# A change to a kernel

A Trainium2 kernel in Tile for eight cores. Each change is traced through the code before it is run; then its result is given, and at the end why.

## The inputs

From the reference program:

~~~python
D_MODEL = 2048
BATCH = 1
SEQ = 512
DEPTH = 1
D_MIX = D_MODEL
WIDTH_A = D_MIX // 2
WIDTH_B = D_MIX - WIDTH_A
CHUNK = 128
HEADS_A = 8
DH_A = WIDTH_A // HEADS_A
HEADS_B = 16
DH_B = WIDTH_B // HEADS_B
Q_BLOCK = 128
EPS = 1e-6
SPLIT_SIZES = (WIDTH_A, WIDTH_A, WIDTH_A, WIDTH_B, WIDTH_B, WIDTH_B, WIDTH_B, HEADS_B)
D_IN = sum(SPLIT_SIZES)
kernel_name = "hybrid_gmlp_forgetting_attn_block"
_drawn_inputs = setup_float32
def setup_float32(seed: int = 0) -> dict:
    key = jax.random.key(0)
    ks = jax.random.split(key, 16)
    f32 = jnp.float32
    nrm = lambda k, shape: jax.random.normal(k, shape, dtype=f32)
    row_scale = (1.0 / jnp.sqrt(jnp.arange(1, CHUNK + 1, dtype=f32)))[None, None, :, None]
    b_f = jnp.linspace(1.0, 5.0, HEADS_B, dtype=f32)[None, :] + 0.1 * nrm(ks[11], (DEPTH, HEADS_B))
    return {
        "x": nrm(ks[0], (BATCH, SEQ, D_MODEL)),
        "c": nrm(ks[1], (BATCH, D_MODEL)),
        "norm_g": 1.0 + 0.1 * nrm(ks[2], (DEPTH, D_MODEL)),
        "w_ada": nrm(ks[3], (DEPTH, D_MODEL, 3 * D_MODEL)) * D_MODEL ** -0.5,
        "b_ada": 0.01 * nrm(ks[4], (DEPTH, 3 * D_MODEL)),
        "w_in": nrm(ks[5], (DEPTH, D_MODEL, D_IN)) * D_MODEL ** -0.5,
        "ln_v_g": 1.0 + 0.1 * nrm(ks[6], (DEPTH, WIDTH_A)),
        "ln_v_b": 0.01 * nrm(ks[7], (DEPTH, WIDTH_A)),
        "w_s": nrm(ks[8], (DEPTH, HEADS_A, CHUNK, CHUNK)) * row_scale,
        "b_s": 1.0 + 0.1 * nrm(ks[9], (DEPTH, HEADS_A, CHUNK)),
        "b_f": b_f,
        "w_out": nrm(ks[10], (DEPTH, D_MIX, D_MODEL)) * D_MIX ** -0.5,
        "final_g": 1.0 + 0.1 * nrm(ks[12], (D_MODEL,)),
    }
def setup_float32(seed=0):
    import zlib
    import numpy as np
    out = dict(_drawn_inputs(seed))
    spreads = {}
    factors = {'b_ada': 4.974, 'ln_v_b': 8.0}
    for name, (base, spread) in spreads.items():
        noise = np.random.default_rng([zlib.crc32(name.encode()), seed]).standard_normal(out[name].shape)
        drawn = base * np.exp(spread * noise) if base else spread * noise
        out[name] = __import__('jax').numpy.asarray(drawn.astype(out[name].dtype))
    for name, factor in factors.items():
        out[name] = (out[name] * factor).astype(out[name].dtype)
    return out
def setup_inputs():
    return {k: jnp.asarray(v).astype(jnp.bfloat16) for k, v in setup_float32(0).items()}
~~~

## The kernel

This version passes the check below.

~~~python
from contextlib import ExitStack
from concourse import mybir
import concourse.bass as bass
bf = mybir.dt.bfloat16
f32 = mybir.dt.float32
i32 = mybir.dt.int32
ACT = mybir.ActivationFunctionType
ALU = mybir.AluOpType
AX = mybir.AxisListType
ET = mybir.EngineType
PS = bass.MemoryType.PSUM
EPS = 1e-6
NEG = -1.0e30
def input_shard_spec():
    r = ("core_a", "core_b", "hbm")
    return {
        "c": (None, r),
        "w_ada": (None, r, None),
        "ln_v_g": (None, r),
        "ln_v_b": (None, r),
        "w_s": (None, r, None, None),
        "b_s": (None, r, None),
        "b_f": (None, r),
        "w_out": (None, None, r),
        "final_g": (r,),
    }
def kernel(tc, ins, outs):
    nc = tc.nc
    x, c, w_ada, b_ada, w_in = ins["x"], ins["c"], ins["w_ada"], ins["b_ada"], ins["w_in"]
    out = outs[0]
    V, S, T, G, D = nc.vector, nc.scalar, nc.tensor, nc.gpsimd, nc.sync
    dep = lambda a, b: tc.add_manual_dep(
        a.ins, b.ins.name, mybir.DependencyInfo(mybir.DependencyClass.Sync, mybir.DependencyReason.DATA), reason="order")
    with ExitStack() as es:
        sb = es.enter_context(tc.tile_pool(name="sb", bufs=1))
        rot = es.enter_context(tc.tile_pool(name="rot", bufs=2))
        rot3 = es.enter_context(tc.tile_pool(name="rot3", bufs=4))
        pz = es.enter_context(tc.tile_pool(name="pz", bufs=4, space=PS))
        pq = es.enter_context(tc.tile_pool(name="pq", bufs=2, space=PS))
        pt = es.enter_context(tc.tile_pool(name="pt", bufs=1, space=PS))
        pm = es.enter_context(tc.tile_pool(name="pm", bufs=1, space=PS))
        def t(shape, dt, name):
            return sb.tile(shape, dt, name=name)
        modr = [t([128, 9, 16], f32, f"modr{s}") for s in range(2)]
        xq = [t([128, 4, 8, 64], bf, f"xq{q}") for q in range(4)]
        str_ = t([128, 8, 8], f32, "statr")
        gr = t([128, 8, 2], f32, "gater")
        yr = [t([128, 8, 2, 128], bf, f"yr{i}") for i in range(4)]
        fr = [t([128, 8, 129], f32, f"fr{i}") for i in range(4)]
        ident = t([128, 128], bf, "ident")
        G.memset(ident[:], 0.0)
        G.affine_select(out=ident[:], in_=ident[:], compare_op=ALU.not_equal, fill=1.0, base=0,
                        pattern=[[-1, 128]], channel_multiplier=1)
        eps = t([128, 1], f32, "eps")
        G.memset(eps[:], EPS)
        ones = t([128, 128], f32, "ones")
        G.memset(ones[:], 1.0)
        triu = t([128, 128], f32, "triu")
        G.affine_select(out=triu[:], in_=ones[:], compare_op=ALU.is_ge, fill=0.0, base=0,
                        pattern=[[1, 128]], channel_multiplier=-1)
        mneg = t([128, 128], bf, "mneg")
        G.memset(mneg[:], 0.0)
        G.affine_select(out=mneg[:], in_=mneg[:], compare_op=ALU.is_ge, fill=NEG, base=0,
                        pattern=[[-1, 128]], channel_multiplier=1)
        idf = t([128, 128], f32, "idf")
        G.tensor_copy(out=idf[:], in_=ident[:])
        qka = t([128, 4, 2, 2, 68], bf, "qka")
        qa, ka = qka[:, :, 0], qka[:, :, 1]
        G.memset(qa, 8.0)
        scr = t([128, 4], f32, "scr")
        dummy = t([128, 512], bf, "dummy")
        G.memset(dummy[:], 0.0)
        es.enter_context(nc.allow_low_precision(reason="bf16 data path"))
        cc = es.enter_context(tc.collective(
            replica_groups=[list(range(8))],
            shared_outs=[*[b[:, 0:8] for b in modr]] + [b[:] for b in (*xq, str_, gr, *yr, *fr)], sems=16))
        sems = list(cc.sems)
        def bcast(o, i, **kw):
            s = sems.pop(0)
            n = cc.remote_dma_broadcast_einops(o, i, remote_sem=s, **kw)
            trig = cc.last_trigger
            cc.wait_inc(s, n, acquire=[o])
            return trig
        es.enter_context(tc.manual_schedule(engines={ET.PE, ET.Activation, ET.DVE, ET.SP}))
        chain = []
        def load(o, i, gate=4):
            d = D.dma_start(out=o, in_=i)
            if len(chain) >= gate:
                dep(d, chain[-gate])
            chain.append(d)
            return d
        pid = D.partition_id()
        xown = t([64, 2048], bf, "xown")
        D.dma_start(out=xown[:], in_=x[0, bass.ds(pid * 64, 64), :])
        cc2 = t([128, 2], bf, "cc2")
        pack = t([64, 128], bf, "pack")
        wada = [t([128, 2, 2, 1024], bf, f"wada{s}") for s in range(2)]
        wadg = t([128, 2, 2048], bf, "wadg")
        ada_src = w_ada[0, :, 0:4096].rearrange("(k p) (g h c) -> p h k g c", p=128, g=2, h=2)
        S.dma_start(out=wada[0][:, 0, 0], in_=ada_src[:, 0, 0, 0])
        S.dma_start(out=cc2[:], in_=c[0, :].rearrange("(k p) -> p k", p=128))
        S.dma_start(out=wada[0][:, 0, 1], in_=ada_src[:, 0, 0, 1])
        S.activation(out=scr[:, 0:1], in_=eps[:], func=ACT.Gelu)
        load(wada[0][:, 1], ada_src[:, 0, 1])
        D.dma_start(out=pack[0:48, :], in_=b_ada[0, :].rearrange("(k p) -> k p", p=128))
        D.dma_start(out=pack[48:64, :], in_=ins["norm_g"][0, :].rearrange("(k p) -> k p", p=128))
        bsT = t([128, 1], bf, "bsT")
        lng = t([128, 128], bf, "lng")
        lnb = t([128, 128], bf, "lnb")
        bfb = t([128, 2], bf, "bfb")
        wsn = t([128, 128], bf, "wsn")
        fgb = t([128, 256], bf, "fgb")
        w1 = t([128, 16, 386], bf, "w1")
        w2 = t([128, 16, 512], bf, "w2")
        wsrc = w_in[0, :, 0:7168].rearrange("(k p) (g c) -> p k g c", p=128, c=1024)[:, :, :, bass.ds(pid * 128, 128)]
        fsrc = w_in[0, :, bass.ds(pid * 2 + 7168, 2)].rearrange("(k p) c -> p k c", p=128)
        def ld1(k, n):
            for i, g in enumerate((1, 3, 4)):
                load(w1[:, k:k + n, i * 128:(i + 1) * 128], wsrc[:, k:k + n, g])
        def ld2(k, n):
            for i, g in enumerate((0, 2, 5, 6)):
                load(w2[:, k:k + n, i * 128:(i + 1) * 128], wsrc[:, k:k + n, g])
        load(w1[:, :, 384:386], fsrc)
        ld1(0, 4)
        la = load(wada[1][:, 0], ada_src[:, 1, 0])
        load(wada[1][:, 1], ada_src[:, 1, 1])
        D.dma_start(out=bfb[:], in_=ins["b_f"][0, :].unsqueeze(0).to_broadcast([128, 2]))
        ld1(4, 4)
        lb = chain[-3]
        ld1(8, 4)
        ld1(12, 4)
        nw2 = len(chain)
        ld2(0, 4)
        D.dma_start(out=wsn[:], in_=ins["w_s"][0, 0])
        D.dma_start(out=bsT[:], in_=ins["b_s"][0, 0, :].unsqueeze(1))
        ld2(4, 4)
        ld2(8, 4)
        load(wadg[:], w_ada[0, :, 4096:6144].rearrange("(k p) c -> p k c", p=128))
        ld2(12, 4)
        bgb = t([128, 256], bf, "bgb")
        wo = t([128, 16, 256], bf, "wo")
        xs = t([128, 4, 256], bf, "xs")
        D.dma_start(out=bgb[:], in_=b_ada[0, bass.ds(pid * 256 + 4096, 256)].unsqueeze(0).to_broadcast([128, 256]))
        D.dma_start(out=lng[:], in_=ins["ln_v_g"][0, :].unsqueeze(0).to_broadcast([128, 128]))
        D.dma_start(out=lnb[:], in_=ins["ln_v_b"][0, :].unsqueeze(0).to_broadcast([128, 128]))
        load(wo[:, 0:8], ins["w_out"][0, 0:1024].rearrange("(k p) c -> p k c", p=128))
        load(wo[:, 8:16], ins["w_out"][0, 1024:2048].rearrange("(k p) c -> p k c", p=128))
        load(xs[:], x[0, :, bass.ds(pid * 256, 256)].rearrange("(n p) c -> p n c", p=128))
        D.dma_start(out=fgb[:], in_=ins["final_g"][:].unsqueeze(0).to_broadcast([128, 256]))
        th = t([128, 2], f32, "th")
        ch = t([128, 2], f32, "ch")
        cO = t([128, 2], bf, "cO")
        S.activation(out=th[:], in_=cc2[:], func=ACT.Tanh, scale=0.5)
        V.tensor_scalar(out=ch[:], in0=cc2[:], scalar1=0.5, scalar2=None, op0=ALU.mult)
        V.scalar_tensor_tensor(out=cO[:], in0=th[:], scalar=1.0, in1=ch[:], op0=ALU.add, op1=ALU.mult)
        S.activation(out=scr[:, 1:2], in_=eps[:], func=ACT.Sqrt)
        xn = t([64, 2048], bf, "xn")
        sq = xn
        ssum = t([64, 2], f32, "ssum")
        rst = t([64, 1], f32, "rst")
        h0 = 1088
        S.activation(out=sq[:, 0:h0], in_=xown[:, 0:h0], func=ACT.Square, accum_out=ssum[:, 0:1])
        V.scalar_tensor_tensor(out=sq[:, h0:2048], in0=xown[:, h0:2048], scalar=1.0, in1=xown[:, h0:2048],
                               op0=ALU.mult, op1=ALU.mult, accum_out=ssum[:, 1:2])
        V.tensor_scalar(out=ssum[:, 1:2], in0=ssum[:, 1:2], scalar1=1.0 / 2048, scalar2=EPS, op0=ALU.mult, op1=ALU.add)
        S.activation(out=rst[:], in_=ssum[:, 0:1], func=ACT.Sqrt, scale=1.0 / 2048, bias=ssum[:, 1:2])
        V.reciprocal(out=rst[:], in_=rst[:])
        packT = t([128, 64], f32, "packT")
        ps = pt.tile([128, 64], bf, name="t")
        T.transpose(out=ps[:], in_=pack[:], identity=ident[0:64, 0:64])
        S.copy(out=packT[:], in_=ps[:])
        xnT = t([128, 16, 64], bf, "xnT")
        def own(q):
            V.tensor_scalar(out=xn[:, q * 512:(q + 1) * 512], in0=xown[:, q * 512:(q + 1) * 512],
                            scalar1=rst[:], scalar2=None, op0=ALU.mult)
            pp = pq.tile([128, 4, 64], bf, name="q")
            for k in range(4):
                T.transpose(out=pp[:, k, :], in_=xn[:, (q * 4 + k) * 128:(q * 4 + k + 1) * 128],
                            identity=ident[0:64, 0:64])
            return pp
        def own2(q, pp):
            tt = V.tensor_tensor(out=xnT[:, q * 4:(q + 1) * 4, :], in0=pp[:],
                            in1=packT[:, 48 + q * 4:52 + q * 4].unsqueeze(2).to_broadcast([128, 4, 64]), op=ALU.mult)
            return tt, bcast(xq[q][:], xnT[:, q * 4:(q + 1) * 4, :], repeat="R p k t -> S p k R t")
        hT = t([128, 16, 512], bf, "hT")
        asc = t([128, 2, 16], f32, "asc")
        for s in range(2):
            G.tensor_copy(out=modr[s][:, 8, 0:8], in_=packT[:, s * 8:8 + s * 8])
            G.tensor_scalar(out=modr[s][:, 8, 8:16], in0=packT[:, 16 + s * 8:24 + s * 8], scalar1=1.0, scalar2=None,
                            op0=ALU.add)
        def gemv(s):
            gp = pt.tile([128, 16], f32, name="t")
            for g in range(2):
                for j in range(8):
                    col = g * 8 + j
                    for kk in range(2):
                        T.matmul(out=gp[:, col:col + 1], lhsT=wada[s][:, kk, g, j * 128:(j + 1) * 128],
                                 rhs=cO[:, kk:kk + 1], start=(kk == 0), stop=(kk == 1))
            ms = t([128, 16], f32, f"ms{s}")
            cp = S.copy(out=ms[:], in_=gp[:])
            bcast(modr[s][:, 0:8], ms[:], repeat="R p f -> S p R f")
            return cp
        def coef(s):
            V.tensor_reduce(out=asc[:, s], in_=modr[s][:].rearrange("p r f -> p f r"), axis=AX.X, op=ALU.add)
        def make_h(k):
            V.tensor_scalar(out=hT[:, k, :], in0=xq[k // 4][:, k % 4].rearrange("p r t -> p (r t)"),
                            scalar1=asc[:, k // 8, 8 + k % 8:9 + k % 8], scalar2=asc[:, k // 8, k % 8:k % 8 + 1], op0=ALU.mult, op1=ALU.add)
        def warm(n):
            wz = pt.tile([128, 512], f32, name="t")
            for _ in range(n):
                T.matmul(out=wz[:], lhsT=ident[:], rhs=dummy[:], start=True, stop=True)
        gemv(0)
        p0 = own(0)
        dep(la, own2(0, p0)[0])
        p1_ = own(1)
        own2(1, p1_)
        p2_ = own(2)
        dep(own2(2, p2_)[1], la)
        p3_ = own(3)
        dep(own2(3, p3_)[1], lb)
        warm(3)
        coef(0)
        for k in range(8):
            make_h(k)
        z1 = [pz.tile([128, 512], f32, name="z") for _ in range(4)]
        def p1(k, n):
            T.matmul(out=z1[n][:, 0:386], lhsT=hT[:, k, n * 128:(n + 1) * 128], rhs=w1[:, k, :],
                     start=(k == 0), stop=(k == 15))
        for k in range(4):
            for n in range(4):
                p1(k, n)
        gemv(1)
        warm(6)
        for k in range(4, 8):
            for n in range(4):
                p1(k, n)
        coef(1)
        for k in range(8, 16):
            make_h(k)
        for k in range(8, 12):
            for n in range(4):
                p1(k, n)
        wsT = t([128, 128], bf, "wsT")
        ps = pt.tile([128, 128], bf, name="t")
        T.transpose(out=ps[:], in_=wsn[:], identity=ident[:])
        V.tensor_copy(out=wsT[:], in_=ps[:])
        G.affine_select(out=wsT[:], in_=wsT[:], compare_op=ALU.is_ge, fill=0.0, base=0,
                        pattern=[[1, 128]], channel_multiplier=-1)
        va = t([128, 4, 128], f32, "va")
        vb = t([128, 4, 128], bf, "vb")
        st = t([128, 8], f32, "st")
        vsq = t([128, 128], bf, "vsq")
        fz = t([128, 4, 2], f32, "fz")
        S.activation(out=scr[:, 0:1], in_=eps[:], func=ACT.Gelu)
        for n in range(4):
            for k in range(12, 16):
                p1(k, n)
            V.tensor_tensor(out=fz[:, n], in0=z1[n][:, 384:386], in1=bfb[:], op=ALU.add)
            S.activation(out=va[:, n], in_=z1[n][:, 0:128], func=ACT.Gelu, accum_out=st[:, n:n + 1])
            V.tensor_copy(out=qka[:, n, :, :, 0:64],
                          in_=z1[n][:, 128:384].rearrange("p (g h d) -> p g h d", g=2, h=2))
            S.activation(out=vsq[:], in_=va[:, n], func=ACT.Square, accum_out=st[:, 4 + n:5 + n])
        bcast(str_[:], st[:], repeat="R p f -> S p R f")
        z2 = {}
        def p2(k, n):
            if n not in z2:
                z2[n] = pz.tile([128, 512], f32, name="z")
            T.matmul(out=z2[n][:], lhsT=hT[:, k, n * 128:(n + 1) * 128], rhs=w2[:, k, :],
                     start=(k == 0), stop=(k == 15))
        def pair(*ks):
            for k in ks:
                p2(k, 0)
                p2(k, 1)
        fa = t([128, 8], f32, "fa")
        S.activation(out=fa[:], in_=fz[:].rearrange("p n h -> p (n h)"), func=ACT.Softplus, scale=-1.0)
        S.activation(out=scr[:, 1:2], in_=eps[:], func=ACT.Exp)
        qT = t([67, 2, 512], bf, "qT")
        kT = t([67, 2, 512], bf, "kT")
        def tr(src, h):
            ps = pt.tile([128, 512], bf, name="t")
            for n in range(4):
                T.transpose(out=ps[0:67, n * 128:(n + 1) * 128], in_=src[:, n, h, 0:67], identity=ident[:])
            if src is qa:
                V.tensor_scalar(out=qT[:, h, :], in0=ps[0:67, :], scalar1=0.125, scalar2=None, op0=ALU.mult)
            else:
                (S.copy if h else V.tensor_copy)(out=kT[:, h, :], in_=ps[0:67, :])
        pair(0, 1, 2)
        tr(qa, 0)
        pair(3)
        tr(qa, 1)
        Fp = pm.tile([128, 512], f32, name="m")
        T.matmul(out=Fp[:, 0:8], lhsT=triu[:], rhs=fa[:], start=True, stop=False, skip_group_check=True)
        for m in range(3):
            T.matmul(out=Fp[:, 2 * m + 2:8], lhsT=ones[:],
                     rhs=fa[:, 2 * m:2 * m + 2].unsqueeze(1).to_broadcast([128, 3 - m, 2]),
                     start=False, stop=(m == 2), skip_group_check=True)
        nF = t([128, 4, 2], f32, "nF")
        Fv = Fp[:, 0:8].rearrange("p (n h) -> p n h", h=2)
        V.tensor_copy(out=ka[:, :, :, 64], in_=Fv)
        V.tensor_tensor(out=nF[:], in0=Fv, in1=ka[:, :, :, 64], op=ALU.subtract)
        V.tensor_copy(out=ka[:, :, :, 65], in_=nF[:])
        V.tensor_tensor(out=ka[:, :, :, 66], in0=nF[:], in1=ka[:, :, :, 65], op=ALU.subtract)
        pair(4)
        tr(ka, 0)
        pair(5)
        tr(ka, 1)
        PT = {}
        rs = {}
        Pt = {}
        sbk = [pq.tile([128, 512], f32, name="q"), pq.tile([128, 512], f32, name="q")]
        def score(i):
            n, h = units[i]
            L = (n + 1) * 128
            sp = sbk[i % 4]
            T.matmul(out=sp[:, 0:L], lhsT=qT[:, h, n * 128:L], rhs=kT[:, h, 0:L], start=True, stop=False,
                     skip_group_check=True)
            T.matmul(out=sp[:, n * 128:L], lhsT=ident[:], rhs=mneg[:], start=False, stop=True,
                     skip_group_check=True)
            nm = t([128, 1], f32, f"nm{n}{h}")
            V.tensor_reduce(out=nm[:], in_=sp[:, 0:L], axis=AX.X, op=ALU.max, negate=True)
            P = Pt[n, h] = rot3.tile([128, 512], bf, name="P")
            r = rs[n, h] = t([128, 1], f32, f"rs{n}{h}")
            S.activation(out=P[:, 0:L], in_=sp[:, 0:L], func=ACT.Exp, bias=nm[:], accum_out=r[:])
        def ptr(i):
            n, h = units[i]
            L = (n + 1) * 128
            P, r = Pt[n, h], rs[n, h]
            ptp = (pm if i % 2 else pt).tile([128, 512], bf, name="m" if i % 2 else "t")
            for m in range(n + 1):
                T.transpose(out=ptp[:, m * 128:(m + 1) * 128], in_=P[:, m * 128:(m + 1) * 128], identity=ident[:])
            p = PT[n, h] = t([128, 512], bf, f"PT{n}{h}")
            (S.copy if h else V.tensor_copy)(out=p[:, 0:L], in_=ptp[:, 0:L])
            V.reciprocal(out=r[:], in_=r[:])
        units = [(n, h) for n in (3, 2, 1, 0) for h in range(2)]
        sr = t([128, 8], f32, "sr")
        mu = t([128, 4], f32, "mu")
        var = t([128, 4], f32, "var")
        rv = t([128, 4], f32, "rv")
        hv = t([128, 4], f32, "hv")
        wv = t([128, 4], f32, "wv")
        vl = t([128, 4, 128], bf, "vl")
        def ln_a():
            V.tensor_reduce(out=sr[:], in_=str_[:].rearrange("p r f -> p f r"), axis=AX.X, op=ALU.add)
            G.tensor_scalar(out=mu[:], in0=sr[:, 0:4], scalar1=1.0 / 1024, scalar2=None, op0=ALU.mult)
            G.tensor_tensor(out=var[:], in0=mu[:], in1=mu[:], op=ALU.mult)
            G.tensor_scalar(out=hv[:], in0=sr[:, 4:8], scalar1=1.0 / 1024, scalar2=None, op0=ALU.mult)
            G.tensor_tensor(out=var[:], in0=hv[:], in1=var[:], op=ALU.subtract)
            G.tensor_scalar(out=var[:], in0=var[:], scalar1=0.0, scalar2=EPS, op0=ALU.max, op1=ALU.add)
        def ln_b():
            V.tensor_scalar(out=rv[:].bitcast(i32), in0=var[:].bitcast(i32), scalar1=1, scalar2=None,
                            op0=ALU.arith_shift_right)
            V.tensor_scalar(out=rv[:].bitcast(i32), in0=rv[:].bitcast(i32), scalar1=-1, scalar2=0x5F3759DF,
                            op0=ALU.mult, op1=ALU.add)
            G.tensor_scalar(out=hv[:], in0=var[:], scalar1=-0.5, scalar2=None, op0=ALU.mult)
            for _ in range(3):
                G.tensor_tensor(out=wv[:], in0=rv[:], in1=rv[:], op=ALU.mult)
                G.tensor_tensor(out=wv[:], in0=wv[:], in1=hv[:], op=ALU.mult)
                G.tensor_scalar(out=wv[:], in0=wv[:], scalar1=1.5, scalar2=None, op0=ALU.add)
                G.tensor_tensor(out=rv[:], in0=rv[:], in1=wv[:], op=ALU.mult)
        def ln_c(n):
            V.scalar_tensor_tensor(out=va[:, n], in0=va[:, n], scalar=mu[:, n:n + 1], in1=lng[:],
                                   op0=ALU.subtract, op1=ALU.mult)
            V.scalar_tensor_tensor(out=vl[:, n], in0=va[:, n], scalar=rv[:, n:n + 1], in1=lnb[:],
                                   op0=ALU.mult, op1=ALU.add)
        pair(6)
        sbk += [pz.tile([128, 512], f32, name="z"), pz.tile([128, 512], f32, name="z")]
        score(0)
        score(1)
        pair(7)
        score(2)
        ln_a()
        pair(8)
        score(3)
        ptr(0)
        pair(9)
        ln_b()
        score(4)
        ptr(1)
        pair(10)
        score(5)
        ptr(2)
        gp = pm.tile([128, 16], f32, name="m")
        for j in range(16):
            for kk in range(2):
                T.matmul(out=gp[:, j:j + 1], lhsT=wadg[:, kk, j * 128:(j + 1) * 128],
                         rhs=cO[:, kk:kk + 1], start=(kk == 0), stop=(kk == 1))
        gms = t([128, 16], f32, "gms")
        V.tensor_copy(out=gms[:], in_=gp[:])
        bcast(gr[:], gms[:], rearrange="R p (S j) -> S p R j")
        pair(11)
        score(6)
        ptr(3)
        pair(12)
        score(7)
        S.activation(out=scr[:, 2:3], in_=eps[:], func=ACT.Gelu)
        ptr(4)
        pair(13)
        ptr(5)
        ln_c(0)
        ln_c(1)
        pair(14)
        ptr(6)
        gsum = t([128, 2], f32, "gsum")
        V.tensor_reduce(out=gsum[:], in_=gr[:].rearrange("p r f -> p f r"), axis=AX.X, op=ALU.add)
        dg = t([128, 2, 128], f32, "dg")
        for j in range(2):
            V.tensor_scalar(out=dg[:, j], in0=idf[:], scalar1=gsum[:, j:j + 1], scalar2=None, op0=ALU.mult)
        pair(15)
        ptr(7)
        ln_c(2)
        ln_c(3)
        bs2 = t([128, 1], f32, "bs2")
        V.tensor_copy(out=bs2[:], in_=bsT[:])
        mx = t([128, 512], f32, "mx")
        ob = t([128, 4, 128], f32, "ob")
        yT = [t([128, 2, 128], bf, f"yT{n}") for n in range(4)]
        ys = [t([128, 256], bf, f"y{n}") for n in range(4)]
        sgs = {}
        def ev(n):
            z = z2[n]
            V.tensor_copy(out=vb[:, n], in_=z[:, 256:384])
            tg = rot.tile([128, 2, 128], f32, name="tg")
            gu = t([128, 128], f32, f"gu{n}")
            sg = t([128, 2, 128], f32, f"sg{n}")
            zz = z[:].rearrange("p (g c) -> p g c", c=128)[:, 1:4:2]
            S.activation(out=tg[:], in_=zz, func=ACT.Tanh, scale=0.5)
            S.activation(out=gu[:], in_=z[:, 0:128], func=ACT.Gelu)
            V.scalar_tensor_tensor(out=sg[:], in0=tg[:], scalar=1.0, in1=zz, op0=ALU.add, op1=ALU.mult)
            sgs[n] = (gu, sg)
        def ya(n):
            gu, sg = sgs[n]
            V.tensor_tensor(out=gu[:], in0=gu[:], in1=mx[:, n * 128:(n + 1) * 128], op=ALU.mult)
            V.tensor_tensor(out=ys[n][:, 0:128], in0=gu[:], in1=sg[:, 0], op=ALU.mult)
        def pv(n):
            o = pm.tile([128, 512], f32, name="m")
            for h in range(2):
                for m in range(n + 1):
                    T.matmul(out=o[:, h * 64:(h + 1) * 64], lhsT=PT[n, h][:, m * 128:(m + 1) * 128],
                             rhs=vb[:, m, h * 64:(h + 1) * 64], start=(m == 0), stop=(m == n))
            for h in range(2):
                V.tensor_scalar(out=ob[:, n, h * 64:(h + 1) * 64], in0=o[:, h * 64:(h + 1) * 64],
                                scalar1=rs[n, h][:], scalar2=0.5, op0=ALU.mult, op1=ALU.mult)
            V.tensor_tensor(out=ys[n][:, 128:256], in0=ob[:, n], in1=sgs[n][1][:, 1], op=ALU.mult)
        def ytr(n):
            ps = pt.tile([128, 256], bf, name="t")
            for a in range(2):
                T.transpose(out=ps[:, a * 128:(a + 1) * 128], in_=ys[n][:, a * 128:(a + 1) * 128], identity=ident[:])
            V.tensor_copy(out=yT[n][:], in_=ps[:].rearrange("p (a t) -> p a t", a=2))
            bcast(yr[n][:], yT[n][:], repeat="R p a t -> S p R a t")
        def z2r(n, a, b):
            for k in range(a, b):
                p2(k, n)
        gate = t([128, 256], f32, "gate")
        def wmul(e, i, n):
            e.tensor_tensor(out=wo[:, i:i + n], in0=wo[:, i:i + n],
                            in1=gate[:].unsqueeze(1).to_broadcast([128, n, 256]), op=ALU.mult)
        grow = pq.tile([128, 512], f32, name="q")
        for j in range(2):
            T.matmul(out=grow[:, j * 128:(j + 1) * 128], lhsT=ones[:], rhs=dg[:, j], start=True, stop=True)
        V.tensor_tensor(out=gate[:], in0=grow[:, 0:256], in1=bgb[:], op=ALU.add)
        for i in range(0, 8, 2):
            wmul(G, 8 + i, 2)
        ev(0)
        ev(1)
        z2r(2, 0, 3)
        mp = pq.tile([128, 512], f32, name="q")
        for n in range(4):
            T.matmul(out=mp[:, n * 128:(n + 1) * 128], lhsT=wsT[:], rhs=vl[:, n], start=True, stop=True)
        V.tensor_scalar(out=mx[:], in0=mp[:], scalar1=bs2[:], scalar2=0.5, op0=ALU.add, op1=ALU.mult)
        ya(0)
        z2r(2, 3, 5)
        pv(0)
        pv(1)
        ya(1)
        z2r(2, 5, 10)
        ytr(0)
        ytr(1)
        for i in range(0, 8, 2):
            wmul(V, i, 2)
        z2r(2, 10, 16)
        ev(2)
        ya(2)
        z2r(3, 0, 4)
        pv(2)
        ops = {}
        def oproj(n, js):
            if n not in ops:
                ops[n] = pz.tile([128, 512], f32, name="z")
            for j in js:
                T.matmul(out=ops[n][:, 0:256], lhsT=yr[n][:, j % 8, j // 8, :], rhs=wo[:, j, :], start=(j == 0), stop=False)
            if js[-1] == 15:
                T.matmul(out=ops[n][:, 0:256], lhsT=ident[:], rhs=xs[:, n], start=False, stop=True)
        def oev(n):
            op = ops[n]
            snd = rot.tile([128, 129], f32, name="snd")
            junk = rot.tile([128, 256], f32, name="junk")
            S.activation(out=junk[:], in_=op[:, 0:256], func=ACT.Square, accum_out=snd[:, 128:129])
            V.tensor_tensor(out=snd[:, 0:128].bitcast(bf), in0=op[:, 0:256], in1=fgb[:], op=ALU.mult)
            bcast(fr[n][:], snd[:], repeat="R p f -> S p R f")
        def fin(n):
            sst = rot.tile([128, 1], f32, name="sst")
            V.tensor_reduce(out=sst[:], in_=fr[n][:, :, 128:129].rearrange("p r f -> p (r f)"), axis=AX.X, op=ALU.add)
            S.activation(out=sst[:], in_=sst[:], func=ACT.Sqrt, scale=1.0 / 2048, bias=eps[:])
            V.reciprocal(out=sst[:], in_=sst[:])
            o = rot.tile([128, 8, 256], bf, name="o")
            V.tensor_scalar(out=o[:], in0=fr[n][:, :, 0:128].bitcast(bf), scalar1=sst[:], scalar2=None, op0=ALU.mult)
            D.dma_start(out=out[0, n * 128:(n + 1) * 128, :], in_=o[:].rearrange("p r c -> p (r c)"))
        z2r(3, 4, 8)
        ytr(2)
        oproj(0, range(0, 16))
        oev(0)
        z2r(3, 8, 16)
        ev(3)
        ya(3)
        S.activation(out=scr[:, 3:4], in_=eps[:], func=ACT.Sqrt)
        oproj(1, range(0, 8))
        pv(3)
        oproj(1, range(8, 16))
        fin(0)
        ytr(3)
        oev(1)
        oproj(2, range(16))
        oev(2)
        fin(1)
        oproj(3, range(16))
        oev(3)
        fin(2)
        fin(3)
~~~

## The check

Each version is built for the chip and then run in the instruction-level simulator with its race detector on. The run must end, and the outputs must be finite and agree with the reference within bounds. A version can fail by a data race, a semaphore race, a deadlock, NaN or inf, wrong values, a read of memory that it has not written, or a refusal by the build. The simulator fills memory that was never written with NaN and refuses most reads of bytes that still belong to an earlier tile. Tile gives a tile its slot at its first write; tiles of one tag take their slots in the order in which the code first writes them, while other ready work may be reordered; a deadlock over slots is found when the kernel is built.

## Change 1, to the kernel above

~~~diff
--- before.py
+++ after.py
@@ -214,13 +214,15 @@
         dep(la, own2(0, p0)[0])
         p1_ = own(1)
         own2(1, p1_)
+        coef(0)
+        make_h(0)
+        make_h(1)
         p2_ = own(2)
         dep(own2(2, p2_)[1], la)
         p3_ = own(3)
         dep(own2(3, p3_)[1], lb)
         warm(3)
-        coef(0)
-        for k in range(8):
+        for k in range(2, 8):
             make_h(k)
         z1 = [pz.tile([128, 512], f32, name="z") for _ in range(4)]
         def p1(k, n):
@@ -240,12 +242,6 @@
         for k in range(8, 12):
             for n in range(4):
                 p1(k, n)
-        wsT = t([128, 128], bf, "wsT")
-        ps = pt.tile([128, 128], bf, name="t")
-        T.transpose(out=ps[:], in_=wsn[:], identity=ident[:])
-        V.tensor_copy(out=wsT[:], in_=ps[:])
-        G.affine_select(out=wsT[:], in_=wsT[:], compare_op=ALU.is_ge, fill=0.0, base=0,
-                        pattern=[[1, 128]], channel_multiplier=-1)
         va = t([128, 4, 128], f32, "va")
         vb = t([128, 4, 128], bf, "vb")
         st = t([128, 8], f32, "st")
@@ -259,7 +255,8 @@
             S.activation(out=va[:, n], in_=z1[n][:, 0:128], func=ACT.Gelu, accum_out=st[:, n:n + 1])
             V.tensor_copy(out=qka[:, n, :, :, 0:64],
                           in_=z1[n][:, 128:384].rearrange("p (g h d) -> p g h d", g=2, h=2))
-            S.activation(out=vsq[:], in_=va[:, n], func=ACT.Square, accum_out=st[:, 4 + n:5 + n])
+            V.scalar_tensor_tensor(out=vsq[:], in0=va[:, n], scalar=1.0, in1=va[:, n], op0=ALU.mult, op1=ALU.mult,
+                                   accum_out=st[:, 4 + n:5 + n])
         bcast(str_[:], st[:], repeat="R p f -> S p R f")
         z2 = {}
         def p2(k, n):
@@ -277,7 +274,7 @@
         qT = t([67, 2, 512], bf, "qT")
         kT = t([67, 2, 512], bf, "kT")
         def tr(src, h):
-            ps = pt.tile([128, 512], bf, name="t")
+            ps = (pq if src is ka else pt).tile([128, 512], bf, name="q" if src is ka else "t")
             for n in range(4):
                 T.transpose(out=ps[0:67, n * 128:(n + 1) * 128], in_=src[:, n, h, 0:67], identity=ident[:])
             if src is qa:
@@ -288,6 +285,12 @@
         tr(qa, 0)
         pair(3)
         tr(qa, 1)
+        wsT = t([128, 128], bf, "wsT")
+        ps = pt.tile([128, 128], bf, name="t")
+        T.transpose(out=ps[:], in_=wsn[:], identity=ident[:])
+        V.tensor_copy(out=wsT[:], in_=ps[:])
+        G.affine_select(out=wsT[:], in_=wsT[:], compare_op=ALU.is_ge, fill=0.0, base=0,
+                        pattern=[[1, 128]], channel_multiplier=-1)
         Fp = pm.tile([128, 512], f32, name="m")
         T.matmul(out=Fp[:, 0:8], lhsT=triu[:], rhs=fa[:], start=True, stop=False, skip_group_check=True)
         for m in range(3):
@@ -302,12 +305,12 @@
         V.tensor_tensor(out=ka[:, :, :, 66], in0=nF[:], in1=ka[:, :, :, 65], op=ALU.subtract)
         pair(4)
         tr(ka, 0)
+        tr(ka, 1)
         pair(5)
-        tr(ka, 1)
         PT = {}
         rs = {}
         Pt = {}
-        sbk = [pq.tile([128, 512], f32, name="q"), pq.tile([128, 512], f32, name="q")]
+        sbk = []
         def score(i):
             n, h = units[i]
             L = (n + 1) * 128
@@ -329,7 +332,7 @@
             for m in range(n + 1):
                 T.transpose(out=ptp[:, m * 128:(m + 1) * 128], in_=P[:, m * 128:(m + 1) * 128], identity=ident[:])
             p = PT[n, h] = t([128, 512], bf, f"PT{n}{h}")
-            (S.copy if h else V.tensor_copy)(out=p[:, 0:L], in_=ptp[:, 0:L])
+            (S.copy if h and n != 3 else V.tensor_copy)(out=p[:, 0:L], in_=ptp[:, 0:L])
             V.reciprocal(out=r[:], in_=r[:])
         units = [(n, h) for n in (3, 2, 1, 0) for h in range(2)]
         sr = t([128, 8], f32, "sr")
@@ -357,34 +360,37 @@
                 G.tensor_tensor(out=wv[:], in0=wv[:], in1=hv[:], op=ALU.mult)
                 G.tensor_scalar(out=wv[:], in0=wv[:], scalar1=1.5, scalar2=None, op0=ALU.add)
                 G.tensor_tensor(out=rv[:], in0=rv[:], in1=wv[:], op=ALU.mult)
-        def ln_c(n):
-            V.scalar_tensor_tensor(out=va[:, n], in0=va[:, n], scalar=mu[:, n:n + 1], in1=lng[:],
-                                   op0=ALU.subtract, op1=ALU.mult)
-            V.scalar_tensor_tensor(out=vl[:, n], in0=va[:, n], scalar=rv[:, n:n + 1], in1=lnb[:],
-                                   op0=ALU.mult, op1=ALU.add)
+        def ln_c():
+            for n in range(4):
+                G.tensor_scalar(out=va[:, n], in0=va[:, n], scalar1=mu[:, n:n + 1], scalar2=rv[:, n:n + 1],
+                                op0=ALU.subtract, op1=ALU.mult)
+            G.tensor_tensor(out=va[:], in0=va[:], in1=lng[:].unsqueeze(1).to_broadcast([128, 4, 128]), op=ALU.mult)
+            G.tensor_tensor(out=vl[:], in0=va[:], in1=lnb[:].unsqueeze(1).to_broadcast([128, 4, 128]), op=ALU.add)
+        ln_a()
+        sbk += [pz.tile([128, 512], f32, name="z"), pz.tile([128, 512], f32, name="z")]
+        sbk += [pq.tile([128, 512], f32, name="q"), pq.tile([128, 512], f32, name="q")]
+        score(0)
         pair(6)
-        sbk += [pz.tile([128, 512], f32, name="z"), pz.tile([128, 512], f32, name="z")]
-        score(0)
         score(1)
+        ln_b()
+        ln_c()
         pair(7)
         score(2)
-        ln_a()
         pair(8)
         score(3)
         ptr(0)
         pair(9)
-        ln_b()
         score(4)
         ptr(1)
         pair(10)
-        score(5)
-        ptr(2)
-        gp = pm.tile([128, 16], f32, name="m")
+        gp = pt.tile([128, 16], f32, name="t")
         for j in range(16):
             for kk in range(2):
                 T.matmul(out=gp[:, j:j + 1], lhsT=wadg[:, kk, j * 128:(j + 1) * 128],
                          rhs=cO[:, kk:kk + 1], start=(kk == 0), stop=(kk == 1))
         gms = t([128, 16], f32, "gms")
+        score(5)
+        ptr(2)
         V.tensor_copy(out=gms[:], in_=gp[:])
         bcast(gr[:], gms[:], rearrange="R p (S j) -> S p R j")
         pair(11)
@@ -396,8 +402,6 @@
         ptr(4)
         pair(13)
         ptr(5)
-        ln_c(0)
-        ln_c(1)
         pair(14)
         ptr(6)
         gsum = t([128, 2], f32, "gsum")
@@ -405,25 +409,21 @@
         dg = t([128, 2, 128], f32, "dg")
         for j in range(2):
             V.tensor_scalar(out=dg[:, j], in0=idf[:], scalar1=gsum[:, j:j + 1], scalar2=None, op0=ALU.mult)
+        bs2 = t([128, 1], f32, "bs2")
+        V.tensor_scalar(out=bs2[:], in0=bsT[:], scalar1=0.5, scalar2=None, op0=ALU.mult)
         pair(15)
-        ptr(7)
-        ln_c(2)
-        ln_c(3)
-        bs2 = t([128, 1], f32, "bs2")
-        V.tensor_copy(out=bs2[:], in_=bsT[:])
         mx = t([128, 512], f32, "mx")
-        ob = t([128, 4, 128], f32, "ob")
         yT = [t([128, 2, 128], bf, f"yT{n}") for n in range(4)]
         ys = [t([128, 256], bf, f"y{n}") for n in range(4)]
         sgs = {}
         def ev(n):
             z = z2[n]
-            V.tensor_copy(out=vb[:, n], in_=z[:, 256:384])
             tg = rot.tile([128, 2, 128], f32, name="tg")
             gu = t([128, 128], f32, f"gu{n}")
             sg = t([128, 2, 128], f32, f"sg{n}")
             zz = z[:].rearrange("p (g c) -> p g c", c=128)[:, 1:4:2]
             S.activation(out=tg[:], in_=zz, func=ACT.Tanh, scale=0.5)
+            S.mul(vb[:, n], z[:, 256:384], 0.5)
             S.activation(out=gu[:], in_=z[:, 0:128], func=ACT.Gelu)
             V.scalar_tensor_tensor(out=sg[:], in0=tg[:], scalar=1.0, in1=zz, op0=ALU.add, op1=ALU.mult)
             sgs[n] = (gu, sg)
@@ -432,15 +432,15 @@
             V.tensor_tensor(out=gu[:], in0=gu[:], in1=mx[:, n * 128:(n + 1) * 128], op=ALU.mult)
             V.tensor_tensor(out=ys[n][:, 0:128], in0=gu[:], in1=sg[:, 0], op=ALU.mult)
         def pv(n):
-            o = pm.tile([128, 512], f32, name="m")
+            o = pq.tile([128, 512], f32, name="q")
             for h in range(2):
                 for m in range(n + 1):
                     T.matmul(out=o[:, h * 64:(h + 1) * 64], lhsT=PT[n, h][:, m * 128:(m + 1) * 128],
                              rhs=vb[:, m, h * 64:(h + 1) * 64], start=(m == 0), stop=(m == n))
             for h in range(2):
-                V.tensor_scalar(out=ob[:, n, h * 64:(h + 1) * 64], in0=o[:, h * 64:(h + 1) * 64],
-                                scalar1=rs[n, h][:], scalar2=0.5, op0=ALU.mult, op1=ALU.mult)
-            V.tensor_tensor(out=ys[n][:, 128:256], in0=ob[:, n], in1=sgs[n][1][:, 1], op=ALU.mult)
+                V.scalar_tensor_tensor(out=ys[n][:, 128 + h * 64:192 + h * 64], in0=o[:, h * 64:(h + 1) * 64],
+                                       scalar=rs[n, h][:], in1=sgs[n][1][:, 1, h * 64:(h + 1) * 64],
+                                       op0=ALU.mult, op1=ALU.mult)
         def ytr(n):
             ps = pt.tile([128, 256], bf, name="t")
             for a in range(2):
@@ -454,30 +454,31 @@
         def wmul(e, i, n):
             e.tensor_tensor(out=wo[:, i:i + n], in0=wo[:, i:i + n],
                             in1=gate[:].unsqueeze(1).to_broadcast([128, n, 256]), op=ALU.mult)
-        grow = pq.tile([128, 512], f32, name="q")
+        ev(0)
+        z2r(2, 0, 2)
+        ptr(7)
+        grow = pm.tile([128, 512], f32, name="m")
         for j in range(2):
             T.matmul(out=grow[:, j * 128:(j + 1) * 128], lhsT=ones[:], rhs=dg[:, j], start=True, stop=True)
         V.tensor_tensor(out=gate[:], in0=grow[:, 0:256], in1=bgb[:], op=ALU.add)
         for i in range(0, 8, 2):
             wmul(G, 8 + i, 2)
-        ev(0)
         ev(1)
-        z2r(2, 0, 3)
         mp = pq.tile([128, 512], f32, name="q")
         for n in range(4):
             T.matmul(out=mp[:, n * 128:(n + 1) * 128], lhsT=wsT[:], rhs=vl[:, n], start=True, stop=True)
-        V.tensor_scalar(out=mx[:], in0=mp[:], scalar1=bs2[:], scalar2=0.5, op0=ALU.add, op1=ALU.mult)
-        ya(0)
-        z2r(2, 3, 5)
+        S.activation(out=mx[:], in_=mp[:], func=ACT.Identity, scale=0.5, bias=bs2[:])
+        z2r(2, 2, 4)
         pv(0)
         pv(1)
+        ya(0)
         ya(1)
-        z2r(2, 5, 10)
+        z2r(2, 4, 9)
         ytr(0)
         ytr(1)
         for i in range(0, 8, 2):
             wmul(V, i, 2)
-        z2r(2, 10, 16)
+        z2r(2, 9, 16)
         ev(2)
         ya(2)
         z2r(3, 0, 4)
@@ -502,9 +503,9 @@
             V.tensor_reduce(out=sst[:], in_=fr[n][:, :, 128:129].rearrange("p r f -> p (r f)"), axis=AX.X, op=ALU.add)
             S.activation(out=sst[:], in_=sst[:], func=ACT.Sqrt, scale=1.0 / 2048, bias=eps[:])
             V.reciprocal(out=sst[:], in_=sst[:])
-            o = rot.tile([128, 8, 256], bf, name="o")
-            V.tensor_scalar(out=o[:], in0=fr[n][:, :, 0:128].bitcast(bf), scalar1=sst[:], scalar2=None, op0=ALU.mult)
-            D.dma_start(out=out[0, n * 128:(n + 1) * 128, :], in_=o[:].rearrange("p r c -> p (r c)"))
+            o = xq[n][:].rearrange("p k r t -> p (k r t)").rearrange("p (r c) -> p r c", r=8)
+            V.tensor_scalar(out=o, in0=fr[n][:, :, 0:128].bitcast(bf), scalar1=sst[:], scalar2=None, op0=ALU.mult)
+            D.dma_start(out=out[0, n * 128:(n + 1) * 128, :], in_=xq[n][:].rearrange("p k r t -> p (k r t)"))
         z2r(3, 4, 8)
         ytr(2)
         oproj(0, range(0, 16))
@@ -516,9 +517,9 @@
         oproj(1, range(0, 8))
         pv(3)
         oproj(1, range(8, 16))
-        fin(0)
         ytr(3)
         oev(1)
+        fin(0)
         oproj(2, range(16))
         oev(2)
         fin(1)
~~~

### Trace

1. The hunks, in order.
 - `coef(0)`, `make_h(0)` and `make_h(1)` move ahead of `own(2)`; the loop becomes `range(2, 8)`.
 - The `wsT` block (pt tag t) moves after `tr(qa, 1)`.
 - The square into `vsq` goes from `S.activation` to `V.scalar_tensor_tensor` with `accum_out`.
 - `tr(ka, h)` takes its PSUM tile from pq tag q, and `tr(ka, 1)` moves before `pair(5)`.
 - `sbk` starts empty, then holds two z tiles and two q tiles.
 - `ptr` for n == 3 copies on V.
 - `ln_c` becomes one G function over all four n; `ln_a`, `ln_b` and `ln_c` move up.
 - The gate `gp` moves from pm tag m to pt tag t; `score(5)` and `ptr(2)` now stand between its matmuls and the copy into `gms`.
 - `bs2` is halved; `ob` goes; `vb` is written by `S.mul` with 0.5.
 - `pv` takes pq tag q and writes `ys` by one fused instruction per head; `grow` goes to pm tag m; `ptr(7)` moves after `ev(0)`; `mx` is made on S.
 - `fin` writes through `xq[n]`; `fin(0)` moves after `oev(1)`.

2. Early move. `coef(0)` reads `modr[0]`, whose broadcast is issued in `gemv(0)`, traced earlier. `make_h(0)` reads `xq[0]`, filled by `own2(0, ...)`, also earlier. V now waits for the other cores' `gemv(0)` before `own(2)`. Can that close a cycle across cores? `gemv(0)` needs `wada[0]`, `cc2` and PE, and none of these waits for `own(2)`. `la` waits for the multiply of `own2(0)`, which precedes `coef(0)` on V. No cycle.

3. The square. `va[:, n]` is SBUF f32 from S, `vsq` is SBUF bf16, and the accumulator column is `st[:, 4 + n]`. The same form with `accum_out` is legal on V for `ssum`. All operands start at partition 0, so the Trainium skill's hazard in the VectorE page, two SBUF inputs in different quadrants, is absent. `st` is complete after n = 3, before the broadcast.

4. Tag q (2 slots). First writes in order: four `pp` tiles, `tr(ka,0)`, `tr(ka,1)`, `sbk[2]`, `sbk[3]`, `mp`, then `o` for n = 0, 1, 2, 3. `tr(ka,0)` follows `p2_`, long evacuated. `sbk[2]` is first written by `score(2)`, after V copied `kT` for h = 0. `sbk[3]` is first written by `score(3)`, after S copied h = 1. `mp` waits for the Exp of `score(6)`; `o` for n = 0 waits for that of `score(7)`; `o` for n = 1 waits for the `mx` activation, which precedes it in the code and needs only `mp` and `bs2`. `o` for n = 2 waits for V's two fused reads in `pv(0)`. Every reader that frees a slot precedes the next taker in the code.

5. Tag z (4 slots). `z1[0..3]`, `z2[0]`, `z2[1]`, `sbk[0]`, `sbk[1]`, `z2[2]`, `z2[3]`, then `ops`. `score(0)` is first to write `sbk[0]`, after `z2[0]` and `z2[1]`; all `z1` readers precede it. `z2[2]` is first written in `z2r(2, 0, 2)`, after `score(4)` and `score(5)` have finished with the z half of `sbk`. Indices: i = 0, 4 use `sbk[0]`; i = 3, 7 use `sbk[3]`. Ordered.

6. Tag t (1 slot: `pt` has `bufs=1`). After the moved `wsT` tile, whose V copy follows at once, the takers are `ptr(0)`, then the gate `gp`, then `ptr(2)`. `ptr(0)`: i = 0 gives `pt`, name "t"; its reader is `V.tensor_copy`, traced before `gp`. So `gp` gets the slot.
 For `ptr(2)`: `ptp = (pm if i % 2 else pt).tile(...)` with i = 2 picks `pt`, name "t". Is `gp` released by then? Its only reader is `V.tensor_copy(out=gms[:], in_=gp[:])`, now standing after `ptr(2)`.

7. Could that reader run ahead of `ptr(2)`'s work? `es.enter_context(tc.manual_schedule(engines={ET.PE, ET.Activation, ET.DVE, ET.SP}))` puts PE and DVE in the manually scheduled set, so their streams keep the written order. Near this spot:
 - PE: 32 `gp` matmuls, the `score(5)` matmuls, three transposes of `ptr(2)` (n = 2, so m = 0, 1, 2).
 - V: `tensor_reduce` of `score(5)`, then the copy in `ptr(2)`, `reciprocal`, then the `gms` copy.
 units[2] is (2, 0), so h = 0 and `(S.copy if h and n != 3 else V.tensor_copy)` picks V. V's copy waits for the transposes. The first transpose waits for the slot, hence for the `gms` copy. The `gms` copy sits behind V's copy in the same stream, and V is strict FIFO by the Trainium skill's PSUM page. The cycle is closed with no external event.

8. Might the two tiles have separate slots? `gp` is [128, 16] f32 and `ptp` is [128, 512] bf16, but both carry `name="t"` in a pool of one slot. The PSUM budget is 4 + 2 + 1 + 1 = 8 banks, exactly what a partition has, so pt holds only one bank; a second tag in pt would not fit. Before the change `gp` was in pm and its copy came directly after the matmuls, ahead of `ptr(3)`, the next taker of tag m, so no such cycle existed.

9. Remaining places. Tag m: `Fp`, `ptr(1)`, `ptr(3)`, `ptr(5)`, `ptr(7)`, `grow`; each reader precedes the next taker, `ptr(7)` being copied before `grow`. `ln_c` on G touches only SBUF: `va`, `mu`, `rv`, `lng`, `lnb`, `vl`, so the ban on GpSimd with PSUM is kept. Its `va` writes come after the readers of step 3.

10. Arithmetic. `mx` = 0.5·mp + 0.5·bs equals the old (mp + bs)·0.5. The 0.5 of the attention half moves from the `pv` evacuation into `vb`, once. `(va - mu)·rv·lng + lnb` is the old formula with its factors reordered. In `pv`, `in1` is the matching 64-column half of `sgs[n][1][:, 1]`, written in `ev(n)` before each `pv(n)`. One PSUM input per V instruction holds.

11. `fin` output. `xq[n]` is 4·8·64 = 2048 bf16 per partition, as 8 by 256, written by V after its last reader `make_h`, far earlier on V. Remote writes into it have been waited for by `bcast`. No fault.

12. Weighing. Steps 2 to 5 and 9 to 11 show no fault. The cycle of steps 6 and 7 is certain on every schedule that keeps PE and DVE order: a one-slot tag, a second tile requested, and the first tile's sole reader behind the second tile's reader on the same engine. It should be found when slots are assigned at the build, before any simulated value exists. The forecast is a deadlock over pt's slot between `gp` and the `ptp` of `ptr(2)`.

Verdict before the run: it deadlocks (chance of passing: 3 in 100).

### Result

The version deadlocked.

~~~text
concourse.bass_interp.DeadlockException: Deadlock detected!
Tile t_683 (needed by I-684, InstMatmult from kernel.py::333) is waiting for a slot of tag 't' (without tag= or offset=, a tile's tag is its name) of pool 'pt' (bufs=1); all of that tag's slots are held by t_642.
If the tiles on a line above must be live at the same time, raise bufs= for their tag or give some of them another tag.
Core 0, ins I-685, InstMatmult from kernel.py::333 deadlocked waiting for instruction I-684, InstMatmult from kernel.py::333 to start in instruction I-685
Core 0, ins I-686, InstMatmult from kernel.py::333 deadlocked waiting for instruction I-685, InstMatmult from kernel.py::333 to start in instruction I-686
Core 0, ins I-688, InstTensorCopy from kernel.py::335 deadlocked waiting for instruction I-685, InstMatmult from kernel.py::333 to complete in instruction I-688
Core 0, ins I-688, InstTensorCopy from kernel.py::335 deadlocked waiting for instruction I-684, InstMatmult from kernel.py::333 to complete in instruction I-688
Core 0, ins I-689, InstReciprocal from kernel.py::336 deadlocked waiting for instruction I-688, InstTensorCopy from kernel.py::335 to start in instruction I-689
Core 0, ins I-690, InstTensorCopy from kernel.py::394 deadlocked waiting for instruction I-689, InstReciprocal from kernel.py::336 to start in instruction I-690
Core 0, ins I-691, InstRemoteDMABroadcastHostgenTriggerAnt from kernel.py::80 deadlocked waiting for instruction I-690, InstTensorCopy from kernel.py::394 to complete in instruction I-691
Core 0, ins I-692, InstRemoteWaitInc from kernel.py::82 deadlocked waiting for instruction I
~~~

## Trying a fix

Steps 6 and 7 found it: t_683 is the `ptp` of `ptr(2)`, t_642 the gate `gp`; I-684 waits, I-688 (line 335) needs it, and I-690 (line 394), `gp`'s reader, follows I-688. Tag m frees `gp` before `ptr(3)` and keeps the delayed copy.

~~~diff
--- before.py
+++ after.py
@@ -384,5 +384,5 @@
         ptr(1)
         pair(10)
-        gp = pt.tile([128, 16], f32, name="t")
+        gp = pm.tile([128, 16], f32, name="m")
         for j in range(16):
             for kk in range(2):
~~~

Tag t now passes from `ptr(0)` straight to `ptr(2)`. Tag m passes from `ptr(1)`, copied on V before the gate, to `gp`, then to `ptr(3)`, which stands after the `gms` copy on V. The pools still total 8 banks. The other takers of tags q, z and P have their readers earlier in the code. The remaining risk is a fault hidden by the deadlock, such as a form refused on G in `ln_c` or the reuse of `xq`; none shows. Chance of passing: 90 in 100.

The patched version passed the check.

The run confirms that the gate tile fits in tag m between `ptr(1)` and `ptr(3)` and that no second fault was hidden; the patched version was not run on a chip. The patch cures the fault. It gives up the change's move of `gp` to tag t, so the gate matmuls wait for V's copy in `ptr(1)` instead of that in `ptr(0)`. The delayed copy into `gms` stays.

## Why change 1 failed

The deciding rule comes from the code: in a tag of one slot, a tile's last reader must not stand, in an engine's kept order, behind work that depends on the tag's next tile. The message confirms it. Before the change two things kept this cycle away: `gp` lay in `pm`, and its copy followed its matmuls with no `ptr` between them. The change took back both. The first alone is enough, since `ptr(2)` takes its tile from `pt` and the copy still stands before `ptr(3)`, the next taker of tag m.

On a chip. The build stops while the instructions are being ordered, so no program exists and nothing reaches a chip.

The trace in hindsight. Steps 6 and 7 decided it. The recount agrees: 32 gate matmuls, three transposes for n = 2, and 4 + 2 + 1 + 1 = 8 banks.

Step 11 is false in "Remote writes into it have been waited for by `bcast`". The `cc.wait_inc` in `bcast` only declares the count; it is the later accesses to `xq[n]`, `make_h` first, that wait for it. The conclusion stands.

The patched version keeps all the other edits, so the check accepts them together, those of steps 2 to 5 and 9 to 11 among them. No step named a second fault, and none rested on a left-out line.

To carry over. When a tile is moved into another tag, in SBUF or PSUM, or work is put between its writer and its last reader, find the tile that must take its slot next (with `bufs=1`, the tag's next tile). Then check that this reader precedes, in its engine's kept order, every instruction on that engine that depends on that tile.
